# A change to a kernel

A Trainium2 kernel in raw Bass. Each change is traced through the code before it is run; then its result is given, and at the end why.

## The inputs

From the reference program:

~~~python
D_MODEL = 1024
BATCH = 1
SEQ = 256
DEPTH = 2
D_MIX = D_MODEL
GROUP_W = D_MIX // 4
HEAD_DIM = 64
GLA_HEADS = GROUP_W // HEAD_DIM
GLA_GATE_RANK = 16
GLA_GATE_NORMALIZER = 16.0
GLA_CHUNK = 64
FOX_HEADS = GROUP_W // HEAD_DIM
FOX_BLOCK = 128
SSM_HEADS = GROUP_W // HEAD_DIM
SSM_HEAD_DIM = HEAD_DIM
SSM_GROUPS = 2
SSM_STATE = 128
SSM_CONV = 4
SSM_CHUNK = 128
SSM_XBC = GROUP_W + 2 * SSM_GROUPS * SSM_STATE
SC_GROUPS = 4
SC_CONV = 3
D_FF = 2816
EPS = 1e-6
GLA_COLS = 4 * GROUP_W + GLA_GATE_RANK
FOX_COLS = 3 * GROUP_W + FOX_HEADS
SSM_COLS = GROUP_W + SSM_XBC + SSM_HEADS
SC_COLS = 3 * GROUP_W
IN_COLS = GLA_COLS + FOX_COLS + SSM_COLS + SC_COLS
N_MEM = 256
ATT_GROUPS = ((128, 1), (512, 4), (2048, 16))
N_ATT_GROUPS = len(ATT_GROUPS)
ATT_HEADS = 4
ATT_HEAD_DIM = 128
ATT_WIDTH = ATT_HEADS * ATT_HEAD_DIM
Q_BLOCK = 128
HGRN_EXPAND = 128
HGRN_WIDTH = D_MODEL
HGRN_HEADS = HGRN_WIDTH // HGRN_EXPAND
HGRN_CHUNK = 64
X_HEADS = 4
ROPE_THETA = 10000.0
def setup_inputs(seed=0):
    out = dict(first_inputs(seed))
    for name, value in second_inputs(seed + 1).items():
        if name != "x":
            out[name + "_2"] = value
    return out
def setup_inputs(seed=0):
    import zlib
    import numpy as np
    out = dict(_drawn_inputs(seed))
    spreads = {}
    factors = {'ffn1_norm': 2.892,
     'gla_b_gate': 3.411,
     'gla_norm': 7.067,
     'fox_q_norm': 5.343,
     'fox_k_norm': 6.597,
     'fox_out_norm': 4.093,
     'ssm_conv_b': 2.873,
     'ssm_norm': 4.406,
     'sc_out_norm': 4.464,
     'ffn2_norm': 5.26,
     'ffn1_norm_2': 7.552,
     'mix_norm_2': 4.664,
     'hgrn_lower_bounds_2': 3.732,
     'hgrn_head_norm_2': 8.0,
     'xattn_norm_2': 8.0,
     'mem_norm_2': 8.0,
     'ffn2_norm_2': 8.0,
     'final_norm_2': 2.833}
    for name, (base, spread) in spreads.items():
        noise = np.random.default_rng([zlib.crc32(name.encode()), seed]).standard_normal(out[name].shape)
        drawn = base * np.exp(spread * noise) if base else spread * noise
        out[name] = jnp.asarray(drawn.astype(out[name].dtype))
    for name, factor in factors.items():
        out[name] = (out[name] * factor).astype(out[name].dtype)
    return out
~~~

## The kernel

This version passes the check below. Parts that the changes do not touch are left out, as marked.

~~~python
from contextlib import ExitStack
import numpy as np
import concourse.bass as bass
from concourse import mybir
P = 128
T = 256
TT = T // P
D = 1024
KD = D // P
DFF = 2816
NF = DFF // T
DEPTH = 2
EPS = 1e-6
NEG = -1e30
RING = 6
CW = 256
# ... lines 17 to 31 left out
PROJ2 = ([("f", H_F + CW * c, "F", c) for c in range(4)] + [("q", H_Q + CW * c, "F", c) for c in range(4)]
         + [("i", H_I + CW * c, "T", c) for c in range(4)] + [("og", H_O + CW * c, "F", c) for c in range(4)]
         + [p for g in range(4) for p in
            [(("aq", "ak")[r // 6], AW * (r // 6) + CW * (r % 6), "F", r % 6) for r in range(3 * g, 3 * g + 3)]
            + [("av", 2 * AW + CW * g, "T", g)]]
         + [("av", 2 * AW + CW * c, "T", c) for c in (4, 5)])
GATES = [("gb", G_B + CW * c, "F", c) for c in range(4)] + [("ga", G_A + CW * c, "F", c) for c in range(4)]
# ... lines 39 to 42 left out
ROWS1 = [("ffn1_norm", 8), ("mix_norm", 8), ("ffn2_norm", 8), ("gla_b_gate", 2), ("gla_norm", 2),
         ("fox_out_norm", 2), ("ssm_conv_b", 6), ("ssm_norm", 2), ("sc_out_norm", 2),
         ("ssm_conv_w", 24), ("sc_conv_w", 6), ("fox_q_norm", 1), ("fox_k_norm", 1)]
ROWS2 = [("ffn1_norm_2", 8), ("mix_norm_2", 8), ("hgrn_head_norm_2", 8), ("xattn_norm_2", 8),
         ("mem_norm_2", 8), ("ffn2_norm_2", 8)]
def row_starts(rows):
    at, out = 0, {}
    for name, n in rows:
# ... lines 51 to 53 left out
COL1, NROW1 = row_starts(ROWS1)
COL2, NROW2 = row_starts(ROWS2)
LEVELS = [1, 2, 4, 8, 16, 32, 64, 128]
class Step:
    def __init__(self, eng, sem):
        self.eng, self.sem, self.n = eng, sem, 0
# ... lines 60 to 62 left out
    def wait(self):
        if self.n:
            self.eng.wait_ge(self.sem, self.n)
# ... lines 66 to 68 left out
def build(nc, A, out):
    with ExitStack() as ctx:
        def sb(name, shape, dt=F32):
            return ctx.enter_context(nc.sbuf_tensor(name, shape, dt))
        sems = {}
        scope = [ExitStack()]
        def S(name):
            if name not in sems:
                sems[name] = scope[0].enter_context(nc.semaphore(name))
            return sems[name]
        def clear_signals():
            with nc.Block() as block:
                @block.gpsimd
                def _(pool):
# ... lines 83 to 88 left out
        PS = ctx.enter_context(nc.psum_tensor("PS", [P, 8, 512], F32))
        xT = sb("xT", [P, KD, T])
        hT = sb("hT", [P, KD, T])
        ring = sb("ring", [P, RING, KD * CW])
# ... lines 93 to 101 left out
        cols1 = sb("cols1", [P, DEPTH, NROW1])
        cols2 = sb("cols2", [P, DEPTH, NROW2])
# ... lines 104 to 112 left out
        def carve():
            at = [0]
            def take(*shape, at_=None):
                n = int(np.prod(shape))
                a0 = at[0] if at_ is None else at_
                assert a0 + n <= ARENA, (a0, n)
                ap = arena[:, a0:a0 + n]
                if at_ is None:
                    at[0] += n
                if len(shape) == 1:
                    return ap
                names = "abcd"[:len(shape)]
                return ap.rearrange(f"p ({' '.join(names)}) -> p {' '.join(names)}",
                                    **{c: s for c, s in zip(names, shape)})
            take.at = at
            return take
        def bank(b, n=512):
            return PS[:, b, 0:n]
        def bank2(b):
# ... lines 132 to 137 stand in the diff
            dst = ring[:, n % RING, 0:k * w].rearrange("p (k w) -> p k w", k=k)
            sp.dma_start(dst, src).then_inc(S(f"landed{n % RING}"), 16)
        def chunk(n, k, w):
            return ring[:, n % RING, 0:k * w].rearrange("p (k w) -> p k w", k=k)
        def wait_chunk(pe, n, i=0):
            pe.wait_ge(S(f"landed{n % RING}"), 16 * (n // RING + 1) + i * 16)
        def norm_act(act, p, src, ready=None):
            for j in range(4):
                if ready:
                    act.wait_ge(ready, j + 1)
                act.activation(sq[:, 2 * j:2 * j + 2, :], src[:, 2 * j:2 * j + 2, :], ACT.Square)\
                   .then_inc(S(p + "squares"), 1)
            act.wait_ge(S(p + "sums"), 1)
            act.activation(rstd[:], bank(4, T), ACT.Sqrt, scale=1.0 / D, bias=epst[:, 0:1])\
# ... lines 152 to 168 left out
            dve.wait_ge(S(p + "rstd"), 1)
        def scaled_dve(dve, p, dst, src, gain, with_rstd, ready=None):
            for k in range(KD):
                if ready and k % 2 == 0:
                    dve.wait_ge(ready, k // 2 + 1)
                if with_rstd:
                    dve.scalar_tensor_tensor(dst[:, k, :], src[:, k, :], pcol[:, gain + k:gain + k + 1], rstd[:],
                                             ALU.mult, ALU.mult).then_inc(S(p + "in_ready"), 1)
                else:
                    dve.tensor_scalar(dst[:, k, :], src[:, k, :], pcol[:, gain + k:gain + k + 1], None,
                                      ALU.mult).then_inc(S(p + "in_ready"), 1)
        def ffn_sp(sp, c0, wg, wu, wd):
            def cols(w, s):
# ... lines 182 to 189 stand in the diff
                    n = c0 + 2 + 3 * j
                    load_chunk(sp, n, cols(wg, s), (KD, CW), i)
# ... lines 192 to 198 stand in the diff
                for f in range(2):
                    for k in range(KD):
                        if first and f == 0:
                            pe.wait_ge(S(p + "in_ready"), k + 1)
                        m = pe.matmul(bank2(b)[:, f, :], w[:, k, f * P:(f + 1) * P], hT[:, k, :],
                                      start=(k == 0), stop=(k == KD - 1))
                m.then_inc(S("chunk_done"), 1)
            def down(n, b, i, hs, last):
                w = chunk(n, 2, D)
                wait_chunk(pe, n, i)
                pe.wait_ge(S(p + "hidden"), hs)
                for k in range(2):
                    for o in range(KD):
                        m = pe.matmul(bank2(4 + o // 2)[:, o % 2, :], w[:, k, o * P:(o + 1) * P],
                                      h_ff[:, b, k * T:(k + 1) * T],
# ... lines 214 to 221 stand in the diff
                for j in range(2):
                    n = c0 + 2 + 3 * j
                    up(n, 1 - j, i)
                    up(n + 1, 3 - j, i)
                    down(n + 2, j, i, 2 * i + (1 + j), False)
            down(c0 + 3 * NF - 1, 0, 0, NF, True)
        def zero_sums_pe(pe, p):
            pe.wait_ge(S(p + "root"), 1)
            for b in range(4, 8):
                pe.matmul(bank(b, 2), zeros[:], zeros[:, 0:2], start=True, stop=False, skip_group_check=True)
        def ffn_act(act, p, c0):
            def silu(b, n_gs):
                act.wait_ge(S(p + "gate_scaled"), n_gs)
                act.activation(s_sb[:, b, :], g_sc[:, b, :], ACT.Silu).then_inc(S(p + "silu"), 1)
            silu(0, 1)
            with act.Fori(0, (NF - 1) // 2) as i:
                for j in range(2):
                    silu(1 - j, 2 * i + (2 + j))
        def ffn_dve(dve, p, c0):
            def step(b, s, n_done, n_prev_down):
                dve.wait_ge(S("chunk_done"), n_done)
                dve.tensor_tensor(g_sc[:, b, :].rearrange("p (a n) -> p a n", a=2), bank2(b), over(rstd[:], 2),
                                  ALU.mult).then_inc(S(p + "gate_scaled"), 1)
                dve.wait_ge(S("chunk_done"), n_done + 1)
# ... lines 246 to 249 left out
                if n_prev_down is not None:
                    dve.wait_ge(S("chunk_done"), n_prev_down)
                dve.tensor_tensor(h_ff[:, b, :], s_sb[:, b, :], u_sc[:, b, :], ALU.mult)\
                   .then_inc(S(p + "hidden"), 1)
            step(0, 0, RING + c0 + 1, None)
            with dve.Fori(0, (NF - 1) // 2) as i:
                for j in range(2):
                    n = c0 + 2 + 3 * j
                    step(1 - j, 2 * i + (1 + j), i * RING + (RING + n + 1), i * RING + (RING + n))
            dve.wait_ge(S("chunk_done"), RING + c0 + 3 * NF)
# ... lines 260 to 263 left out
        def gemm_sp(sp, c0, srcs, k=KD):
            for n, src in enumerate(srcs):
                load_chunk(sp, c0 + n, src, (k, CW))
        def gemm_pe(pe, c0, layouts, rhs, k_=KD):
            for n, lay in enumerate(layouts):
                w = chunk(c0 + n, k_, CW)
                b = n
                wait_chunk(pe, c0 + n)
# ... lines 272 to 279 left out
                m.then_inc(S("chunk_done"), 1)
        def gemm_pe1(pe, n, b, rhs, lay="F", kn=KD):
            w = chunk(n, kn, CW)
# ... lines 283 to 288 left out
            m.then_inc(S("chunk_done"), 1)
        def residual_dve(dve, p, c0):
            for n in range(4):
                dve.wait_ge(S("chunk_done"), RING + c0 + n + 1)
                x2 = xT[:, 2 * n:2 * n + 2, :]
                dve.tensor_tensor(x2, bank2(n), x2, ALU.add).then_inc(S(p + "x_ready"), 1)
        def colchunks(w, offs, kt=KD):
            return [w[:, o:o + CW].rearrange("(k p) f -> p k f", p=P) for o in offs]
# ... lines 297 to 326 left out
        def soft_dve(dve, st, sf, between):
            U = len(sf.units)
            p = sf.p
            for u in range(U + 2):
                if u < U:
# ... lines 332 to 335 left out
                    if mask is None:
# ... lines 337 to 350 left out
        def soft_act(act, sf, evacs, between):
            U = len(sf.units)
            p = sf.p
            for u in range(U + 2):
                if u < U:
                    n, mask = sf.units[u]["n"], sf.units[u]["mask"]
                    act.wait_ge(S(p + "max"), u + 1)
                    src = sf.area(u, n) if mask is None else soft_w[:, u % 2, 0:n]
                    act.activation(soft_w[:, u % 2, 0:n], src, ACT.Exp, scale=sf.scale, bias=soft_m[:, u % 2, 1:2],
                                   accum_out=soft_m[:, u % 2, 2:3]).then_inc(S(p + "exp"), 1)
                between(u)
                if 1 <= u <= U:
                    v = u - 1
                    n = sf.units[v]["n"]
                    act.wait_ge(S(p + "turn"), v + 1)
                    if v >= 2:
                        act.wait_ge(S(p + "pv"), v - 1)
                    act.activation(soft_t[:, v % 2, 0:n], sf.area(v, n), ACT.Copy).then_inc(S(p + "turned"), 1)
                if u >= 2 and (u - 2) in evacs:
# ... lines 370 to 377 stand in the diff
        def ffn_dve_all(dve, p, c0, gain, ready):
            scaled_dve(dve, p, hT, xT, gain, False, ready)
            norm_dve(dve, p)
            ffn_dve(dve, p, c0)
        def halves(ap, m):
            v = ap.rearrange("p a t -> p (a t)").rearrange("p (b h m) -> p b h m", h=2, m=m)
            return v[:, :, 0, :], v[:, :, 1, :]
        def last_of(first, m):
            return first[:, :, m - 1:m].broadcast_to([P, first.shape[1], m])
        def apply_scores(pe, b, h, v, a):
            po, ct = 64 * (h % 2), h // 2
            o = bank2(b)[po:po + 64, ct, :]
            pe.matmul(o, v[:, 0, 64 * h:64 * h + 64], a[:, 0:T], start=True, stop=False, skip_group_check=True)
            return pe.matmul(o[:, P:T], v[:, 1, 64 * h:64 * h + 64], a[:, T:T + P], start=False, stop=True,
                             skip_group_check=True)
        def head_norm(dve, st, root, src, ors, gain, tile, gate):
            dve.wait_ge(S(root), 1)
            st.then(dve.reciprocal(ors, ors))
            for c in range(2):
                m = dve.scalar_tensor_tensor(mix[:, tile + c, :], src[:, c, :], pcol[:, gain + c:gain + c + 1],
                                             ors[:, c, :], ALU.mult, ALU.mult)
                if gate is not None:
                    st.then(m)
                    m = dve.tensor_tensor(mix[:, tile + c, :], mix[:, tile + c, :], gate[:, c, :], ALU.mult)
            m.then_inc(S("mix_done"), 1)
# ... lines 403 to 428 stand in the diff
                for m, v in ((ident, 0.0), (ones64, 0.0), (upper, 1.0), (neg_causal, 0.0), (ones, 1.0),
                             (zeros, 0.0), (epst, EPS)):
                    st.then(pool.memset(m[:], v))
                for c in range(2):
                    st.then(pool.memset(ones64[64 * c:64 * c + 64, 64 * c:64 * c + 64], 1.0))
                for c in (0, 2):
                    u = upper[:, c * P:(c + 1) * P]
                    st.then(pool.affine_select(out=u, in_=u, compare_op=ALU.is_ge, fill=0.0, base=0,
                                               pattern=[[1, P]], channel_multiplier=-1))
                u = neg_causal[:, P:2 * P]
                st.then(pool.affine_select(out=u, in_=u, compare_op=ALU.is_ge, fill=NEG, base=0, pattern=[[-1, P]],
                                           channel_multiplier=1))
                pool.affine_select(out=ident[:], in_=ident[:], compare_op=ALU.not_equal, fill=1.0, base=0,
                                   pattern=[[-1, P]], channel_multiplier=1).then_inc(S("masks"), 1)
            @block.tensor
            def _(pe):
# ... lines 445 to 451 left out
                pe.wait_ge(S("rows"), 16 * 2 * (len(ROWS1) + 2 + len(ROWS2)))
                for l in range(DEPTH):
                    pe.transpose(PS[:, 4, l * NROW1:(l + 1) * NROW1], rows_in[0:NROW1, l, :], ident[0:NROW1, 0:NROW1])
                    m = pe.transpose(PS[:, 5, l * NROW2:(l + 1) * NROW2], rows_in[0:NROW2, 2 + l, :],
# ... lines 456 to 458 left out
            def _(dve):
# ... lines 460 to 468 left out
        gq, gk, gg, fq, fk, sz, db, dc, dv = (take(2, T) for _ in range(9))
        gv, fv = take(2, T), take(2, T)
        PAD = 4
        xp, Bp, Cp, cp = (take(2, PAD + T) for _ in range(4))
        xs, Bc, Cc, cc = (take(2, T) for _ in range(4))
# ... lines 474 to 492 left out
        (s_o, s_q, s_r), (g_o, g_q, g_r), (c_q, c_r), (f_o, f_q, f_r) = (
            [take(2, T) for _ in range(n)] for n in (3, 3, 2, 3))
        Fq, Fk = take(2, T), take(2, T)
        with nc.Fori(0, DEPTH) as layer:
            W = {n: A[n][layer] for n in ("ffn1_w_gate", "ffn1_w_up", "ffn1_w_down", "ffn2_w_gate", "ffn2_w_up",
                                          "ffn2_w_down", "w_in", "w_out", "gla_w_gate_up")}
            c_ffn1, c_proj = 0, 3 * NF
            c_out = c_proj + len(PROJ1)
            c_ffn2 = c_out + 4
# ... lines 502 to 514 left out
                        return m
                    def pv(pe, w, h=h, t=t, po=po, ct=ct):
                        o = bank2(3)[po:po + 64, ct, t * P:(t + 1) * P]
                        for j in range(t + 1):
                            m = pe.matmul(o, fv[:, j, 64 * h:64 * h + 64], w[:, j * P:(j + 1) * P],
                                          start=(j == 0), stop=(j == t), skip_group_check=True)
                        return m
                    fox_units.append({"n": P * (t + 1), "mask": neg_causal[:, P * (1 - t):2 * P],
                                      "score": score, "pv": pv})
            fox = Soft("fox_", fox_units, 1.0)
            with nc.Block() as block:
                @block.sync
                def _(sp):
                    ffn_sp(sp, c_ffn1, W["ffn1_w_gate"], W["ffn1_w_up"], W["ffn1_w_down"])
# ... lines 529 to 534 stand in the diff
                    for a in (xp, Bp, Cp, cp):
                        pool.memset(a[:, :, 0:PAD], 0.0).then_inc(S("pool_zero"), 1)
# ... lines 537 to 543 stand in the diff
                        pe.wait_ge(S("mix_in_ready"), k + 1)
                        m = pe.matmul(PS[0:16, 5, 0:T], wsm[:, k, 0:16], hT[:, k, :], start=(k == 0),
                                      stop=(k == KD - 1))
                    m.then_inc(S("lr_psum"), 1)
                    for t in range(2):
                        for k in range(KD):
                            m = pe.matmul(PS[:, 6, 8 * t:8 * t + 8], hT[:, k, t * P:(t + 1) * P], wsm[:, k, 16:24],
                                          start=(k == 0), stop=(k == KD - 1))
                    m.then_inc(S("tok_psum"), 1)
                    def proj(n0, n1):
                        for n in range(n0, n1):
                            if n >= 2:
                                pe.wait_ge(S("proj_out"), n - 1)
                            gemm_pe1(pe, c_proj + n, n % 2, hT, PROJ1[n][2])
# ... lines 558 to 651 left out
                    soft_pe(pe, fox, {}, between)
                    pe.wait_ge(S("fox_sq"), 1)
                    pe.matmul(bank(4), ones64[:], f_q, start=True, stop=True).then_inc(S("fox_sum"), 1)
                    for last in range(2):
                        pe.wait_ge(S("mix_done"), (3, 4)[last])
                        for n in range(4):
                            if not last:
                                wait_chunk(pe, c_out + n)
                            w = chunk(c_out + n, KD, CW)
                            for f in range(2):
                                for k in ((0, 1, 4, 5, 6, 7), (2, 3))[last]:
                                    if n == 3 and f == 0 and k == 0:
                                        pe.wait_ge(S("fox_o_out"), 1)
                                    m = pe.matmul(bank2(n)[:, f, :], w[:, k, f * P:(f + 1) * P], mix[:, k, :],
# ... lines 666 to 672 stand in the diff
                    for o, n, at in ((A_LR, 16, 0), (B_F, 4, 16), (C_DT, 4, 20)):
                        act.dma_start(wsm[:, :, at:at + n], W["w_in"][:, o:o + n]
                                       .rearrange("(k p) f -> p k f", p=P)).then_inc(S("small"), 16)
                    act.dma_start(wgu[0:16, :], W["gla_w_gate_up"]).then_inc(S("small"), 16)
                    for t in range(2):
                        for name, at in (("fox_b_forget", 0), ("ssm_dt_bias", 4)):
                            act.dma_start(tb[:, t, at:at + 4], A[name][layer].partition_broadcast(P))\
                                .then_inc(S("small"), 16)
                    act.dma_start(tD, A["ssm_D"][layer].partition_broadcast(P)).then_inc(S("small"), 16)
                    act.dma_start(tA, A["ssm_A_log"][layer].partition_broadcast(P)).then_inc(S("small"), 16)
                    ffn_act_all(act, "ffn1_", c_ffn1, None)
                    norm_act(act, "mix_", xT, S("ffn1_x_ready"))
                    pads = {"xs": xp, "B": Bp, "C": Cp}
                    dst = {"a_q": gq, "a_k": gk, "a_v": gv, "b_q": fq, "b_k": fk, "b_v": fv, "d_c": dc, "d_v": dv,
                           "d_b": db, "a_g": gg, "c_z": sz}
                    def out_of_bank(n0, n1):
                        for n in range(n0, n1):
                            name = PROJ1[n][0]
                            act.wait_ge(S("chunk_done"), RING + c_proj + n + 1)
# ... lines 692 to 719 left out
                    for c in range(2):
                        g = act.activation(zg[:, c, :], bank2(7)[:, c, :], ACT.Identity,
                                           bias=pcol[:, COL1["gla_b_gate"] + c:COL1["gla_b_gate"] + c + 1])
# ... lines 723 to 733 left out
                    for c in range(6):
                        act.wait_ge(S("conv_acc"), c + 1)
                        a = (xs, Bc, Cc)[c // 2][:, c % 2, :]
                        act.activation(a, a, ACT.Silu, bias=pcol[:, COL1["ssm_conv_b"] + c:COL1["ssm_conv_b"] + c + 1])\
# ... lines 738 to 783 left out
                    ffn_act_all(act, "ffn2_", c_ffn2, S("mixo_x_ready"))
                @block.vector
                def _(dve):
                    st = Step(dve, S("dve_step"))
                    dve.tensor_copy(pcol[:, 0:NROW1].unsqueeze(1), cols1[:, bass.ds(layer, 1), :])\
                       .then_inc(S("cols"), 1)
                    dve.wait_ge(S("cols"), 1)
                    ffn_dve_all(dve, "ffn1_", c_ffn1, COL1["ffn1_norm"], None)
                    norm_dve(dve, "mix_")
                    scaled_dve(dve, "mix_", hT, xT, COL1["mix_norm"], True)
# ... lines 794 to 817 left out
                    for m in (1, 2, 4, 8, 16, 32):
                        first, second = halves(za, m)
                        st.then(dve.tensor_tensor(second, second, last_of(first, m), ALU.add))
                    first, second = halves(za, 64)
                    k64 = K64.rearrange("p a b n -> p (a b) n")
                    dve.tensor_tensor(k64, last_of(first, 64), first, ALU.subtract).then_inc(S("gla_pref"), 1)
                    def conv(c):
                        src = (xp, Bp, Cp)[c // 2][:, c % 2, :]
                        dst = (xs, Bc, Cc)[c // 2][:, c % 2, :]
                        dve.wait_ge(S("proj_out"), 2 + c // 2)
                        w0 = COL1["ssm_conv_w"] + c
                        st.then(dve.tensor_scalar(dst, src[:, PAD:PAD + T], pcol[:, w0 + 18:w0 + 19], None, ALU.mult))
                        for j in range(3):
                            m = dve.scalar_tensor_tensor(dst, src[:, PAD - 3 + j:PAD - 3 + j + T],
# ... lines 832 to 838 left out
                    st.then(dve.tensor_tensor(second, second, last_of(first, 64), ALU.add))
# ... lines 840 to 893 left out
                    for c, (a, r, g) in enumerate(((fq, Fq, "fox_q_norm"), (fk, Fk, "fox_k_norm"))):
                        st.then(dve.reciprocal(r, r))
                        m = dve.scalar_tensor_tensor(a, a, pcol[:, COL1[g]:COL1[g] + 1], r, ALU.mult, ALU.mult)
# ... lines 897 to 908 left out
                    head_norm(dve, st, "ssd_root", s_o, s_r, COL1["ssm_norm"], 4, None)
                    def between(u):
                        if u == 1:
                            head_norm(dve, st, "gla_root", g_o, g_r, COL1["gla_norm"], 0, gg)
                        if u == 2:
# ... lines 914 to 916 left out
                            for c in range(2):
                                w0 = COL1["sc_conv_w"] + c
# ... lines 919 to 925 left out
                        if u == 6:
                            head_norm(dve, st, "sc_root", db, c_r, COL1["sc_out_norm"], 6, None)
                    soft_dve(dve, st, fox, between)
                    head_norm(dve, st, "fox_root", f_o, f_r, COL1["fox_out_norm"], 2, None)
                    residual_dve(dve, "mixo_", c_out)
                    ffn_dve_all(dve, "ffn2_", c_ffn2, COL1["ffn2_norm"], S("mixo_x_ready"))
# ... lines 932 to 957 left out
        memn, kx, qx, ox = (take(KD, T) for _ in range(4))
        vx = take(2, D)
        with nc.Block() as block:
            min_ = hT[:].rearrange("p k t -> p (k t)").rearrange("p (a n) -> p a n", a=TT)
            posi = work[:, 0:T].bitcast(I32)
            ang, nf, rr = work[:, T:2 * T], work[:, 2 * T:3 * T], work[:, 3 * T:4 * T]
            ni = work[:, 4 * T:5 * T].bitcast(I32)
            iot = work[:, 5 * T:6 * T].bitcast(I32)
            low = work[:, 6 * T:7 * T].bitcast(I32)
            invf = work[:, 7 * T:7 * T + 1]
            lbm = work[:, 8 * T:8 * T + 8]
            @block.sync
            def _(sp):
                sp.dma_start(min_, A["mem_2"][0].rearrange("(a p) n -> p a n", p=P)).then_inc(S("mem_in"), 16)
                sp.dma_start(posi, A["positions_2"][0].partition_broadcast(P)).then_inc(S("rope_in"), 16)
                sp.dma_start(invf, A["inv_freq"].rearrange("(p a) -> p a", a=1)).then_inc(S("rope_in"), 16)
# ... lines 974 to 979 stand in the diff
                pool.iota(iot, pattern=[[-1, T]], base=384, channel_multiplier=1).then_inc(S("iota"), 1)
                st.then(pool.memset(lmask, 0.0))
                for c in range(2):
                    q = slice(64 * c, 64 * c + 64)
                    st.then(pool.affine_select(out=lmask[q, 0, :], in_=lmask[q, 0, :], compare_op=ALU.not_equal,
                                               fill=1.0, base=0, pattern=[[-1, 64]], channel_multiplier=1))
                    for l in range(6):
                        m = 1 << l
                        v = lmask[q, l + 1, :].rearrange("p (b h m) -> p b h m", h=2, m=m)[:, :, 1, :]
                        st.then(pool.memset(v, 1.0))
                        st.then(pool.affine_select(out=v, in_=v, compare_op=ALU.is_ge, fill=0.0, base=0,
                                                   pattern=[[-2 * m, 32 // m], [0, m]], channel_multiplier=1))
                        st.then(pool.affine_select(out=v, in_=v, compare_op=ALU.is_ge, fill=0.0, base=m - 1,
# ... lines 993 to 1003 left out
            def _(pe):
# ... lines 1005 to 1010 left out
                pe.wait_ge(S("rows"), 32)
# ... lines 1012 to 1014 left out
            def _(act):
# ... lines 1016 to 1022 left out
            def _(dve):
# ... lines 1024 to 1061 left out
        with nc.Fori(0, DEPTH) as layer:
            W = {n: A[n + "_2"][layer] for n in ("ffn1_w_gu", "ffn1_w_down", "ffn2_w_gu", "ffn2_w_down", "w_in",
                                                 "w_att_branch", "w_hgrn_branch", "w_mix_out", "xattn_wq",
                                                 "xattn_wkv", "xattn_wo")}
            c_ffn1, c_proj = 0, 3 * NF
# ... lines 1067 to 1072 left out
            c_ffn2 = c_xo + 4
            idx = {(name, c): n for n, (name, _, _, c) in enumerate(PROJ2)}
            evens = [CW * c for c in range(4)]
# ... lines 1076 to 1113 left out
                        return m
                    x_units.append({"n": T, "mask": None, "score": score, "pv": pv})
            xatt = Soft("xat_", x_units, 1.0 / 16.0)
            with nc.Block() as block:
                @block.sync
                def _(sp):
                    def ffn(c0, p):
                        ffn_sp(sp, c0, W[p + "_w_gu"][:, 0:DFF], W[p + "_w_gu"][:, DFF:2 * DFF], W[p + "_w_down"])
                    ffn(c_ffn1, "ffn1")
                    gemm_sp(sp, c_proj, colchunks(W["w_in"], [o for _, o, _, _ in PROJ2 + GATES]))
                    gemm_sp(sp, c_hg, colchunks(W["w_hgrn_branch"], evens))
                    gemm_sp(sp, c_att, colchunks(W["w_att_branch"], evens), 4)
                    gemm_sp(sp, c_mix, colchunks(W["w_mix_out"], evens))
                    gemm_sp(sp, c_cross, [colchunks(W["xattn_wq"] if m == "q" else W["xattn_wkv"],
# ... lines 1128 to 1133 stand in the diff
                def proj_pe(pe, n0, n1):
                    for n in range(n0, n1):
                        w = chunk(c_proj + n, KD, CW)
                        wait_chunk(pe, c_proj + n)
                        if n >= 2:
                            pe.wait_ge(S("proj_out"), n - 1)
                        for f in range(2):
                            for k in range(KD):
                                if n == 0 and f == 0:
                                    pe.wait_ge(S("mix_in_ready"), k + 1)
                                a, b = ((w[:, k, f * P:(f + 1) * P], hT[:, k, :]) if PROJ2[n][2] == "F" else
                                        (hT[:, k, f * P:(f + 1) * P], w[:, k, :]))
                                m = pe.matmul(bank2(n % 2)[:, f, :], a, b, start=(k == 0), stop=(k == KD - 1))
                        m.then_inc(S("chunk_done"), 1)
# ... lines 1148 to 1154 stand in the diff
                        h, t, hl, b = u // 2, u % 2, u // 2 % 2, 4 + u % 2
                        if u >= 2:
                            pe.wait_ge(S("hg_masked"), u - 1)
                        for c in range(2):
                            o = t * P + 64 * c
                            for l in range(7):
                                ks, qs = ((hk[:, h, o:o + 64], hq[:, h, o:o + 64]) if l == 0 else
                                          (X[:, l - 1, hl, o:o + 64], X[:, l - 1, hl, o:o + 64]))
                                pe.matmul(PS[64 * c:64 * c + 64, b, 64 * l:64 * l + 64], ks, qs, start=True,
                                          stop=True, skip_group_check=True)
                        o = t * P
                        m = pe.matmul(PS[0:64, b, 448:512], X[:, 6, hl, o:o + 64], X[:, 6, hl, o + 64:o + P],
                                      start=True, stop=True, skip_group_check=True)
                        if t == 1:
# ... lines 1169 to 1231 left out
                        else:
                            pe.wait_ge(S("cross_out"), n - 1)
                        gemm_pe1(pe, c_cross + n, n % 2, hT if m == "q" else memn, "T" if m == "v" else "F")
                    def cross_fill(u):
                        if u in CROSS_FILL:
                            cross_pe(CROSS_FILL[u])
                    pe.wait_ge(S("mem_in_ready"), 8)
                    cross_pe(0)
                    norm_pe(pe, "xa_")
                    for n in range(1, CROSS_AHEAD):
                        if CROSS[n] == ("q", 0):
                            pe.wait_ge(S("xa_in_ready"), 8)
                        cross_pe(n)
# ... lines 1245 to 1251 stand in the diff
                        src = bank2(n % 2)
                        act.wait_ge(S("chunk_done"), RING + c_proj + n + 1)
                        if name in ("aq", "ak"):
                            r = c + (6 if name == "ak" else 0)
                            if r >= 2:
                                act.wait_ge(S("rope"), r - 1)
                            act.activation(rp[:, r % 2, 0], src, ACT.Copy)
                            act.activation(rp[0:64, r % 2, 1], src[64:128], ACT.Copy, scale=-1.0)
                            m = act.activation(rp[64:128, r % 2, 1], src[0:64], ACT.Copy)
                        elif name in ("i", "av"):
                            m = act.activation({"i": hv, "av": av}[name][:, :, CW * c:CW * (c + 1)], src, ACT.Copy)
                        else:
                            dst, f, s = {"f": (hP, ACT.Sigmoid, 1.0), "q": (hq, ACT.Copy, float(P) ** -0.5),
                                         "og": (hog, ACT.Silu, 1.0)}[name]
                            m = act.activation(dst[:, 2 * c:2 * c + 2, :], src, f, scale=s)
                        m.then_inc(S("proj_out"), 1)
                @block.scalar
                def _(act):
                    st = Step(act, S("act_step"))
                    ffn_act_all(act, "ffn1_", c_ffn1, None)
# ... lines 1272 to 1311 left out
                    def gates(u):
                        if 1 <= u < 9:
                            n = u - 1
                            act.wait_ge(S("chunk_done"), RING + c_gate + n + 1)
# ... lines 1316 to 1318 left out
                    def cross_act(n):
                        m, c = CROSS[n]
                        act.wait_ge(S("chunk_done"), RING + c_cross + n + 1)
                        dst = vx[:, :, CW * c:CW * (c + 1)] if m == "v" else (kx, qx)[m == "q"][:, 2 * c:2 * c + 2, :]
# ... lines 1323 to 1331 left out
                    ffn_act_all(act, "ffn2_", c_ffn2, S("xo_x_ready"))
# ... lines 1333 to 1341 left out
                def _(dve):
                    st = Step(dve, S("dve_step"))
                    dve.tensor_copy(pcol[:, 0:NROW2].unsqueeze(1), cols2[:, bass.ds(layer, 1), :])\
                       .then_inc(S("cols"), 1)
                    dve.wait_ge(S("cols"), 1)
                    st.then(dve.tensor_copy(lbc[:, 0:1, :], lb01[:, bass.ds(layer, 1), :]))
                    st.then(dve.tensor_scalar(lbc[:, 1, :], lbc[:, 0, :], -1.0, 1.0, ALU.mult, ALU.add))
                    ffn_dve_all(dve, "ffn1_", c_ffn1, COL2["ffn1_norm_2"], None)
                    norm_dve(dve, "mix_")
                    scaled_dve(dve, "mix_", hT, xT, COL2["mix_norm_2"], True)
# ... lines 1352 to 1362 left out
                    def before(g):
# ... lines 1364 to 1366 left out
                        for l, m in enumerate(LEVELS):
                            first, second = halves(pr, m)
                            xf, xs_ = halves(X[:, l], m)
                            dve.tensor_tensor(xf, last_of(first, m), first, ALU.subtract)
                            dve.tensor_copy(xs_, second).then_inc(S("pre"), 1)
                            dve.wait_ge(S("pre"), 8 * g + l + 1)
                            if m < P:
                                st.then(dve.tensor_tensor(second, second, last_of(first, m), ALU.add))
                    def decayed(g):
                        for l, m in enumerate(LEVELS):
# ... lines 1377 to 1408 left out
                    def hg_output(u):
# ... lines 1410 to 1412 left out
                        elif u == 1:
                            for k in range(KD):
                                gc = COL2["hgrn_head_norm_2"] + k
# ... lines 1416 to 1418 left out
                        elif u == 2:
# ... lines 1420 to 1422 left out
                    for k in range(KD):
                        gc = COL2["mem_norm_2"] + k
# ... lines 1425 to 1427 left out
                    for n in range(8):
                        dve.wait_ge(S("chunk_done"), RING + c_hg + n + 1)
# ... lines 1430 to 1435 left out
                            dve.wait_ge(S("branch_out"), n)
                            st.then(dve.tensor_tensor(brt, bank2(n % 2), sgA[:, 2 * c:2 * c + 2, :], ALU.mult))
                            dve.tensor_tensor(m2, m2, brt, ALU.add).then_inc(S("branch_out"), 1)
                    residual_dve(dve, "mixo_", c_mix)
                    norm_dve(dve, "xa_")
                    scaled_dve(dve, "xa_", hT, xT, COL2["xattn_norm_2"], True)
                    soft_dve(dve, st, xatt, lambda u: None)
                    residual_dve(dve, "xo_", c_xo)
                    ffn_dve_all(dve, "ffn2_", c_ffn2, COL2["ffn2_norm_2"], S("xo_x_ready"))
            clear_signals()
        end_part()
        with nc.Block() as block:
            rows = sq[:].rearrange("p k t -> p (k t)").rearrange("p (a n) -> p a n", a=TT)
# ... lines 1449 to 1454 stand in the diff
            @block.scalar
            def _(act):
                norm_act(act, "fin_", xT)
            @block.tensor
            def _(pe):
                pe.wait_ge(S("rows"), 16)
                pe.transpose(bank(0, 8), prow[0:8, :], ident[0:8, 0:8]).then_inc(S("cols_turn"), 1)
                norm_pe(pe, "fin_")
                for a in range(TT):
                    for k in range(KD):
                        if a == 0:
                            pe.wait_ge(S("fin_in_ready"), k + 1)
                        m = pe.transpose(PS[:, 2 * a + k // 4, (k % 4) * P:(k % 4 + 1) * P],
# ... lines 1468 to 1471 left out
            def _(dve):
                dve.wait_ge(S("cols_turn"), 1)
                dve.tensor_copy(pcol[:, 0:8], bank(0, 8)).then_inc(S("cols"), 1)
                dve.wait_ge(S("cols"), 1)
                norm_dve(dve, "fin_")
                scaled_dve(dve, "fin_", hT, xT, 0, True)
                for j in range(4):
                    dve.wait_ge(S("row_turn"), j + 1)
                    dve.tensor_copy(rows[:, j // 2, 512 * (j % 2):512 * (j % 2) + 512], bank(j))\
                       .then_inc(S("rows_out"), 1)
        end_part()
_INS = ['x', 'ffn1_norm', 'ffn1_w_gate', 'ffn1_w_up', 'ffn1_w_down', 'mix_norm', 'w_in', 'gla_w_gate_up',
        'gla_b_gate', 'gla_norm', 'fox_b_forget', 'fox_q_norm', 'fox_k_norm', 'fox_out_norm', 'ssm_conv_w',
        'ssm_conv_b', 'ssm_dt_bias', 'ssm_A_log', 'ssm_D', 'ssm_norm', 'sc_conv_w', 'sc_out_norm', 'w_out',
        'ffn2_norm', 'ffn2_w_gate', 'ffn2_w_up', 'ffn2_w_down', 'mem_2', 'positions_2', 'ffn1_norm_2',
        'ffn1_w_gu_2', 'ffn1_w_down_2', 'mix_norm_2', 'w_in_2', 'hgrn_lower_bounds_2', 'hgrn_head_norm_2',
# ... lines 1488 to 1509 left out
~~~

## The check

Each version is built for the chip and then run in the instruction-level simulator with its race detector on. The run must end, and the outputs must be finite and agree with the reference within bounds. A version can fail by a data race, a semaphore race, a deadlock, NaN or inf, wrong values, a read of memory that it has not written, or a refusal by the build. The simulator fills memory that was never written with NaN and refuses most reads of bytes that still belong to an earlier tile.

## Change 1, to the kernel above

~~~diff
--- before.py
+++ after.py
@@ -132,6 +132,18 @@
             return PS[:, b, :].rearrange("p (a n) -> p a n", a=2)
         def over(ap, k):
             return ap.unsqueeze(1).broadcast_to([P, k, ap.shape[-1]])
+        ahead = {stack: [ctx.enter_context(nc.semaphore(f"ahead{stack}_{j}")) for j in range(2)]
+                 for stack in (1, 2)}
+        def first_chunks(stack, layer):
+            wg, wu = ((A["ffn1_w_gate"][layer], A["ffn1_w_up"][layer]) if stack == 1 else
+                      (A["ffn1_w_gu_2"][layer][:, 0:DFF], A["ffn1_w_gu_2"][layer][:, DFF:2 * DFF]))
+            return [w[:, 0:CW].rearrange("(k p) f -> p k f", p=P) for w in (wg, wu)]
+        def load_ahead(sp, stack, layer, n_chunks=None):
+            for j, src in enumerate(first_chunks(stack, layer)):
+                if n_chunks is not None:
+                    last_user = (n_chunks - 1 - j) // RING * RING + j
+                    sp.wait_ge(S("chunk_done"), RING + last_user + 1)
+                sp.dma_start(chunk(j, KD, CW), src).then_inc(ahead[stack][j], 16)
         def load_chunk(sp, n, src, dst_shape, i=0):
             sp.wait_ge(S("chunk_done"), n + 1 + i * RING)
             k, w = dst_shape
@@ -182,8 +194,9 @@
                 return w[:, bass.ts(s, CW)].rearrange("(k p) f -> p k f", p=P)
             def rows(s):
                 return wd[bass.ts(s, T), :].rearrange("(k p) f -> p k f", p=P)
-            load_chunk(sp, c0, cols(wg, 0), (KD, CW))
-            load_chunk(sp, c0 + 1, cols(wu, 0), (KD, CW))
+            if c0:
+                load_chunk(sp, c0, cols(wg, 0), (KD, CW))
+                load_chunk(sp, c0 + 1, cols(wu, 0), (KD, CW))
             with sp.Fori(0, (NF - 1) // 2) as i:
                 for j in range(2):
                     s = 2 * i + (1 + j)
@@ -192,7 +205,7 @@
                     load_chunk(sp, n + 1, cols(wu, s), (KD, CW), i)
                     load_chunk(sp, n + 2, rows(s - 1), (2, D), i)
             load_chunk(sp, c0 + 3 * NF - 1, rows(NF - 1), (2, D))
-        def ffn_pe(pe, p, c0):
+        def ffn_pe(pe, p, c0, stack, layer):
             def up(n, b, i=0, first=False):
                 w = chunk(n, KD, CW)
                 wait_chunk(pe, n, i)
@@ -214,8 +227,11 @@
                                       start=False, stop=(last and k == 1),
                                       skip_group_check=True)
                 m.then_inc(S("chunk_done"), 1)
-            up(c0, 0, first=True)
-            up(c0 + 1, 2)
+            for j in range(2):
+                if c0 == 0:
+                    pe.wait_ge(ahead[stack][j], 16 * layer + 16)
+                    pe.sem_inc(S(f"landed{j}"), 16)
+                up(c0 + j, 2 * j, first=(j == 0))
             norm_pe(pe, p)
             zero_sums_pe(pe, p)
             with pe.Fori(0, (NF - 1) // 2) as i:
@@ -370,8 +386,6 @@
                     act.wait_ge(S(p + "pv"), u - 1)
                     dst, src = evacs[u - 2]
                     act.activation(dst, src, ACT.Copy).then_inc(S(p + "o_out"), 1)
-        def ffn_pe_all(pe, p, c0):
-            ffn_pe(pe, p, c0)
         def ffn_act_all(act, p, c0, ready):
             norm_act(act, p, xT, ready)
             ffn_act(act, p, c0)
@@ -403,26 +417,29 @@
         with nc.Block() as block:
             xin = hT[:].rearrange("p k t -> p (k t)").rearrange("p (a n) -> p a n", a=TT)
             rows_in = sq[:, 0:2, :].rearrange("p a t -> p (a t)").rearrange("p (l n) -> p l n", l=4)
+            def rows_dma(eng, l):
+                for name, n in ROWS1:
+                    r = rows_in[COL1[name]:COL1[name] + n, l, :]
+                    src = A[name][l]
+                    if name in ("fox_q_norm", "fox_k_norm"):
+                        for c in range(2):
+                            eng.dma_start(r[:, 64 * c:64 * c + 64], src.rearrange("(a n) -> a n", a=1))\
+                               .then_inc(S("rows"), 16)
+                    elif name.endswith("conv_w"):
+                        eng.dma_start(r, src.rearrange("j (k p) -> (j k) p", p=P)).then_inc(S("rows"), 16)
+                    else:
+                        eng.dma_start(r, src.rearrange("(k p) -> k p", p=P)).then_inc(S("rows"), 16)
+                for name, n in ROWS2:
+                    eng.dma_start(rows_in[COL2[name]:COL2[name] + n, 2 + l, :],
+                                  A[name][l].rearrange("(k p) -> k p", p=P)).then_inc(S("rows"), 16)
             @block.sync
             def _(sp):
                 sp.dma_start(xin, A["x"][0].rearrange("(a p) n -> p a n", p=P)).then_inc(S("x_in"), 16)
+                rows_dma(sp, 1)
+                load_ahead(sp, 1, 0)
             @block.scalar
             def _(act):
-                for l in range(DEPTH):
-                    for name, n in ROWS1:
-                        r = rows_in[COL1[name]:COL1[name] + n, l, :]
-                        src = A[name][l]
-                        if name in ("fox_q_norm", "fox_k_norm"):
-                            for c in range(2):
-                                act.dma_start(r[:, 64 * c:64 * c + 64], src.rearrange("(a n) -> a n", a=1))\
-                                   .then_inc(S("rows"), 16)
-                        elif name.endswith("conv_w"):
-                            act.dma_start(r, src.rearrange("j (k p) -> (j k) p", p=P)).then_inc(S("rows"), 16)
-                        else:
-                            act.dma_start(r, src.rearrange("(k p) -> k p", p=P)).then_inc(S("rows"), 16)
-                    for name, n in ROWS2:
-                        act.dma_start(rows_in[COL2[name]:COL2[name] + n, 2 + l, :],
-                                      A[name][l].rearrange("(k p) -> k p", p=P)).then_inc(S("rows"), 16)
+                rows_dma(act, 0)
             @block.gpsimd
             def _(pool):
                 st = Step(pool, S("pool_step"))
@@ -529,6 +546,7 @@
                     gemm_sp(sp, c_proj, colchunks(W["w_in"], [o for _, o, _ in PROJ1]))
                     gemm_sp(sp, c_out, colchunks(W["w_out"], [CW * c for c in range(4)]))
                     ffn_sp(sp, c_ffn2, W["ffn2_w_gate"], W["ffn2_w_up"], W["ffn2_w_down"])
+                    load_ahead(sp, 1, 1 - layer, c_ffn2 + 3 * NF)
                 @block.gpsimd
                 def _(pool):
                     pool.memset(at_, 0.0).then_inc(S("pool_zero"), 1)
@@ -537,7 +555,7 @@
                 @block.tensor
                 def _(pe):
                     pe.sem_inc(S("chunk_done"), RING)
-                    ffn_pe_all(pe, "ffn1_", c_ffn1)
+                    ffn_pe(pe, "ffn1_", c_ffn1, 1, layer)
                     norm_pe(pe, "mix_")
                     pe.wait_ge(S("small"), 16 * 10)
                     for k in range(KD):
@@ -666,7 +684,7 @@
                                                   start=(f == 0 and k == 0), stop=(k == 3), skip_group_check=True)
                             if last:
                                 m.then_inc(S("chunk_done"), 1)
-                    ffn_pe_all(pe, "ffn2_", c_ffn2)
+                    ffn_pe(pe, "ffn2_", c_ffn2, 1, layer)
                 @block.scalar
                 def _(act):
                     st = Step(act, S("act_step"))
@@ -974,6 +992,9 @@
                 for l in range(DEPTH):
                     sp.dma_start(prow[8 * l:8 * l + 8, :], A["hgrn_lower_bounds_2"][l]
                                  .rearrange("(k p) -> k p", p=P)).then_inc(S("rows"), 16)
+                for j in range(2):
+                    sp.wait_ge(ahead[1][j], 16 * (DEPTH + 1))
+                load_ahead(sp, 2, 0)
             @block.gpsimd
             def _(pool):
                 st = Step(pool, S("pool_step"))
@@ -1128,6 +1149,7 @@
                                                     [CW * c + (D if m == "v" else 0)])[0] for m, c in CROSS])
                     gemm_sp(sp, c_xo, colchunks(W["xattn_wo"], evens))
                     ffn(c_ffn2, "ffn2")
+                    load_ahead(sp, 2, 1 - layer, c_ffn2 + 3 * NF)
                 @block.gpsimd
                 def _(pool):
                     pool.memset(hat[64:P, :, 0:64], 0.0).then_inc(S("pool_zero"), 1)
@@ -1148,7 +1170,7 @@
                 @block.tensor
                 def _(pe):
                     pe.sem_inc(S("chunk_done"), RING)
-                    ffn_pe_all(pe, "ffn1_", c_ffn1)
+                    ffn_pe(pe, "ffn1_", c_ffn1, 2, layer)
                     norm_pe(pe, "mix_")
                     proj_pe(pe, 0, 16)
                     def hg_maps(u):
@@ -1245,7 +1267,7 @@
                     soft_pe(pe, xatt, {4: 1, 6: 2}, cross_fill)
                     pe.wait_ge(S("xat_o_out"), 4)
                     gemm_pe(pe, c_xo, "FFFF", ox)
-                    ffn_pe_all(pe, "ffn2_", c_ffn2)
+                    ffn_pe(pe, "ffn2_", c_ffn2, 2, layer)
                 def proj_act(act, n0, n1):
                     for n in range(n0, n1):
                         name, _, _, c = PROJ2[n]
@@ -1449,6 +1471,8 @@
             @block.sync
             def _(sp):
                 sp.dma_start(prow[0:8, :], A["final_norm_2"].rearrange("(k p) -> k p", p=P)).then_inc(S("rows"), 16)
+                for j in range(2):
+                    sp.wait_ge(ahead[2][j], 16 * (DEPTH + 1))
                 sp.wait_ge(S("rows_out"), 4)
                 sp.dma_start(out[0].rearrange("(a p) n -> p a n", p=P), rows).then_inc(S("stored"), 16)
                 sp.wait_ge(S("stored"), 16)
~~~

### Trace

**Step 1. The hunks in diff order.**
- Helpers: four semaphores `ahead1_0`, `ahead1_1`, `ahead2_0`, `ahead2_1`, entered in `ctx`, not in `sems`; `first_chunks`; `load_ahead`, which writes ring slots 0 and 1.
- `ffn_sp`: chunks `c0` and `c0 + 1` are loaded only if `c0` is nonzero.
- `ffn_pe`: new arguments; for `c0 == 0` it waits on `ahead`, then adds 16 to `landed0` and `landed1`; banks 0 and 2 as before.
- `ffn_pe_all` is removed.
- First block: row DMAs split over SP (l=1) and ACT (l=0), all on `rows`; SP then preloads stack 1, layer 0.
- Stack 1 loop: `load_ahead(sp, 1, 1 - layer, c_ffn2 + 3 * NF)` at SP's end; two PE calls renamed.
- Middle block: SP waits on `ahead[1]`, then preloads stack 2.
- Stack 2 loop: the same tail load and two PE calls.
- Last block: SP waits on `ahead[2]` before the store.

**Step 2. Are the names and shapes sound?** `load_ahead` calls `chunk`, defined a few lines later in `build`, but the call comes only when the blocks are traced. `chunk(j, KD, CW)` is `ring[:, j, 0:2048]` viewed [128, 8, 256]. The source is `w[:, 0:CW]`, rearranged to [128, 8, 256]. The old `cols(wg, 0)` took `bass.ts(0, 256)`, the same columns. For stack 2 the up half starts at column `DFF`, as `ffn` in the second loop passes it. Loaded bytes match what chunks 0 and 1 held. All four `ffn_pe_all` calls in the diff become `ffn_pe` with stack and layer, so no printed caller of the removed name remains.

**Step 3. The row DMAs.** PE waits for `16 * 2 * (len(ROWS1) + 2 + len(ROWS2))` = 32 * 21 = 672. Per layer, `rows_dma` issues 11 single DMAs from `ROWS1`, 4 for the two fox norms (two each), and 6 from `ROWS2`: 21. Two queues give 42 * 16 = 672. Could the two queues meet the wait early? The Trainium skill's DMA page warns that a shared semaphore's intermediate counts prove nothing. This wait needs the full total, so every DMA must have finished. The destinations are disjoint: l and 2 + l select different slices of `rows_in`.

**Step 4. `ahead` counts in stack 1.** Before the loop each `ahead[1][j]` receives 16. At layer 0 PE waits for `16 * 0 + 16` = 16. The tail of layer 0 loads layer `1 - 0` = 1 and the count reaches 32. At layer 1 PE waits for 32. The tail of layer 1 loads layer 0 again, unused, and the count reaches 48. The middle block waits for `16 * (DEPTH + 1)` = 48. Can the second DMA's early engine increments satisfy the wait for 16? The second DMA is issued only after a `chunk_done` value that PE reaches after chunk 0, so after that wait. One DMA per semaphore is in flight at a time, and each wait has a single way of being met.

**Step 5. Does clearing disturb these?** `clear_signals` has left-out lines; the printed `S` keeps its names in `sems`, and `ahead` is not made through `S`. If the clear covers `sems`, the counts 16, 32, 48 survive the iteration, as the waits require. A load still in flight at the clear increments only `ahead`, so no cleared semaphore receives a late increment from it.

**Step 6. `landed` with a PE increment.** Chunk 0: PE passes the `ahead` wait, executes `pe.sem_inc(S("landed0"), 16)`, and `wait_chunk(pe, 0)` needs `16 * (0 + 1)` = 16. The next increment of `landed0` is the DMA of chunk 6. `load_chunk` there waits `chunk_done >= 7`; the preset `RING` = 6 plus chunk 0's completion gives 7. So landed0 goes 16, then 32, and `wait_chunk(pe, 6)` wants 32. Slot 1 follows: chunk 7 waits for 8, after chunk 1. In the Fori, j=1, i=0 gives n=5, 6, 7; 6 and 7 use exactly these values. A middle trip, i=2, j=1, `n + 1` = 6: wait 7 + 12 = 19, landed0 target 32 + 32 = 64, chunk 18's value. Had the SP load been skipped without the PE increment, this would fall short by 16; the increment restores it. A semaphore race here finds no second source.

**Step 7. SP after the skip.** SP's first load is chunk 2, which waits `chunk_done >= 3`; the preset 6 meets it, and slots 2 to 5 are free. The lost waits for 1 and 2 were weaker than this one. Chunk 2's wait still follows PE's preset, so nothing in the ring is written before the iteration starts, except the intended preload.

**Step 8. Can the tail load overwrite a slot still read?** With N = `c_ffn2 + 3 * NF`, `last_user` for j=0 is the largest multiple of 6 not above N - 1; for j=1 the largest number 1 mod 6 not above N - 1. Example N = 100: j=0 gives 96, j=1 gives (98 // 6) * 6 + 1 = 97. The wait is 6 + 96 + 1 = 103, and 104 for j=1. All are in the second ffn's last 33 chunks, consumed strictly in order by `up`, `up`, `down`, with `chunk_done` attached to each chunk's last matmul. The Trainium skill's TensorE page says matmuls complete in program order, so at that count all reads of the slot are over. The highest possible wait is 6 + N, which PE reaches, so SP does not hang.

**Step 9. Does PE see the data in the next trip?** The DMA writes the slot, then full `ahead` arrives, then PE waits on it before the increment and the matmul of `up`. The same engine carries wait and read, so the read is ordered after the write, without leaning on the block end. Never-written bytes are not read: both slots are filled before the first trip by `load_ahead(sp, 1, 0)`.

**Step 10. Overlapping writes between parts.** The unused layer-0 reload of stack 1 may still be landing in the middle block. SP waits for 48 on both j before `load_ahead(sp, 2, 0)`, closing the write-after-write. For stack 2 the last block waits for 48 before the store, so nothing is in flight at the end. Does other code in those blocks use ring slots 0 and 1? Among others, the printed first block uses `hT` and `sq`, the middle one `hT`, `work` and `prow`, the last `sq`, `hT` and `prow`. The declarations of `work` and `prow` are left out, so no aliasing can be shown.

**Step 11. New register expressions.** `16 * layer + 16` has the form of the passing `16 * (n // RING + 1) + i * 16`. `1 - layer` subtracts the loop variable from 1; its values are 1 and 0, inside the depth of 2. The Trainium skill does not say how the builder lowers it, so no fault can be claimed.

**Step 12. Weighing.** No printed line gives a failure. The riskiest new access is the tail DMA into slots 0 and 1 while PE finishes the second ffn; `sp.wait_ge(S("chunk_done"), RING + last_user + 1)` closes it, and `pe.wait_ge(ahead[stack][j], 16 * layer + 16)` closes the read that follows. What remains is left-out clearing, unseen buffers and the subtraction. The forecast is a pass.

Verdict before the run: it passes the check (chance of passing: 83 in 100).

### Result

The version passed the check.

## Why change 1 passed

A near version failed with a data race:

~~~text
RaceCondition: Single-core race (core 0)
WRITE(ring) without proper synchronization with prior op WRITE(ring) that updates ahead1_0 to 48, but this WRITE only waited on ahead1_0 >= 32. Both are SDMA packets (numbered per (queue, engine) ring, over the whole run, in the order their producers registered them): prior is packets on HWDGE queue of SP (qSPDynamicHW) engines 0,1,2,3,4,5,6,7,8,9,10,11,12,13,14,15 (#190 on engine 0); current is packets on HWDGE queue of SP (qSPDynamicHW) engines 0,1,2,3,4,5,6,7,8,9,10,11,12,13,14,15 (#197 on engine 0): same ring (engine 0), but no packet from #190 up to (not including) #197 carries DMB or WB, [cut]
[cut]
~~~

From that version to this one:

~~~diff
--- before.py
+++ after.py
@@ -993,4 +993,6 @@
                     sp.dma_start(prow[8 * l:8 * l + 8, :], A["hgrn_lower_bounds_2"][l]
                                  .rearrange("(k p) -> k p", p=P)).then_inc(S("rows"), 16)
+                for j in range(2):
+                    sp.wait_ge(ahead[1][j], 16 * (DEPTH + 1))
                 load_ahead(sp, 2, 0)
             @block.gpsimd
@@ -1471,5 +1473,4 @@
                 sp.dma_start(prow[0:8, :], A["final_norm_2"].rearrange("(k p) -> k p", p=P)).then_inc(S("rows"), 16)
                 for j in range(2):
-                    sp.wait_ge(ahead[1][j], 16 * (DEPTH + 1))
                     sp.wait_ge(ahead[2][j], 16 * (DEPTH + 1))
                 sp.wait_ge(S("rows_out"), 4)
~~~

The place most easily broken is `load_ahead(sp, 2, 0)` in the middle block. It passes no `n_chunks`, so it waits on no `chunk_done` before it writes ring slots 0 and 1. The last trip of the first loop has already issued `load_ahead(sp, 1, 1 - layer, c_ffn2 + 3 * NF)` into the same slots. That is the third load per semaphore, it brings `ahead1_0` to 48, and no matmul consumes it. PE's own waits reach only 16 and 32.

The near version waited for 48 only in the last block. Its message names a WRITE(ring) that updates `ahead1_0` to 48 and a later one that "only waited on ahead1_0 >= 32". Only the middle preload into slot 0 fits the second, though the message prints no source line. Both went through the SP queue. The DMA page of the Trainium skill states the rule: one queue does not order two DMAs' writes, and the full completion count does.

The line `sp.wait_ge(ahead[1][j], 16 * (DEPTH + 1))` now stands before the preload and asks for 48. Stack 2's last reload gets its wait in the last block. Elsewhere `RING + last_user + 1` holds the tail load until the slot's last reader is done.

The trace in hindsight. The forecast was right. Step 10 decided it: it found that the unused reload may still be landing in the middle block and closed it with the wait for 48, the same pair that the near version's message reports. Step 4 supplied the counts 16, 32, 48, which recount correctly, as do 42 row DMAs and 672 in step 3. Step 12 ranked the tail DMA as riskiest rather than the middle preload. Step 5 rested on the left-out body of `clear_signals`, step 10 on the left-out declarations of `work` and `prow`, and step 11 on how `1 - layer` is lowered; the pass settles these doubts for the checker, not for a chip.

To carry over. When a prefetch is moved across a loop's end, count the last trip's unused load too, and check that the next DMA into those bytes waits for its full completion count, even when both are issued on one queue.
